# A change to a kernel

A Trainium2 kernel in raw Bass. Each change is traced through the code before it is run; then its result is given, and at the end why.

## The inputs

From the reference program:

~~~python
D_MODEL = 1024
BATCH = 1
SEQ = 128
DEPTH = 2
DEC_BATCH = 1
DEC_SEQ = 128
PAST_LEN = 128
GRID_W = 64
HEAD_DIM = 64
N_MOD = 6
RMS_EPS = 1e-6
N_ATTN_LAYERS = (DEPTH + 1) // 2
N_REC_LAYERS = DEPTH // 2
A_HEADS = D_MODEL // (2 * HEAD_DIM)
A_KV_HEADS = A_HEADS // 4
WINDOW = 128
ROPE_BASE = 10000.0
QBLK = 128
B_HEADS = D_MODEL // (2 * HEAD_DIM)
NA_ROWS = 8
NA_COLS = 16
C_DIM = D_MODEL // 2
C_SHORT = 3
C_EMB = 33
C_FFN = 64
HYENA_MIN_DECAY = math.log(1e-2) / 1.5
HYENA_MAX_DECAY = math.log(1e-2) / 0.3
D_KDIM = 128
D_VDIM = 128
D_HEADS = (D_MODEL // 2) // D_VDIM
D_CHUNK = 32
N_EXPERTS = 64
TOP_K = 8
D_EXPERT = 256
D_SHARED = 256
ROUTE_SCALE = 2.5
MOE_BLK = 128
A_Q = A_HEADS * HEAD_DIM
A_KV = A_KV_HEADS * HEAD_DIM
B_W = B_HEADS * HEAD_DIM
ATTN_SPLITS = (A_Q, A_KV, A_KV, B_W, B_W, B_W)
ATTN_IN = A_Q + 2 * A_KV + 3 * B_W
D_KTOT = D_HEADS * D_KDIM
D_VTOT = D_HEADS * D_VDIM
REC_SPLITS = (3 * C_DIM, D_KTOT, D_KTOT, D_KTOT, D_VTOT, D_VTOT)
~~~

The reference program's inputs, by name, type and shape:

~~~text
x_prompt: float32 [1, 128, 1024]
x_sample: float32 [1, 128, 1024]
cache_a_k: float32 [1, 1, 128, 2, 64]
cache_a_v: float32 [1, 1, 128, 2, 64]
cache_b_k: float32 [1, 1, 128, 8, 64]
cache_b_v: float32 [1, 1, 128, 8, 64]
state_d_fwd: float32 [1, 1, 4, 128, 128]
state_d_bwd: float32 [1, 1, 4, 128, 128]
c: float32 [1, 1024]
c_ctx: float32 [1024]
w_ada: float32 [2, 1024, 6144]
b_ada: float32 [2, 6144]
norm_mix: float32 [2, 1024]
norm_ffn: float32 [2, 1024]
w_in_attn: float32 [1, 1024, 2304]
w_out_attn: float32 [1, 1024, 1024]
sink_a: float32 [1, 8]
rpb_b: float32 [1, 8, 15, 31]
w_in_rec: float32 [1, 1024, 4096]
w_out_rec: float32 [1, 1024, 1024]
conv_w: float32 [1, 3, 1536]
conv_b: float32 [1, 1536]
filt_w1: float32 [1, 33, 64]
filt_b1: float32 [1, 64]
filt_w2: float32 [1, 64, 64]
filt_b2: float32 [1, 64]
filt_w3: float32 [1, 64, 64]
filt_b3: float32 [1, 64]
filt_freq: float32 [1, 64]
filt_w4: float32 [1, 64, 1024]
d_skip: float32 [1, 512]
lb_fwd: float32 [2, 512]
lb_bwd: float32 [2, 512]
norm_d: float32 [1, 128]
w_router: float32 [2, 1024, 64]
router_bias: float32 [2, 64]
w_gate: float32 [2, 64, 1024, 256]
w_up: float32 [2, 64, 1024, 256]
w_down: float32 [2, 64, 256, 1024]
ws_gate: float32 [2, 1024, 256]
ws_up: float32 [2, 1024, 256]
ws_down: float32 [2, 256, 1024]
final_norm: float32 [1024]
~~~

## The kernel

This version passes the check below. Parts that the changes do not touch are left out, as marked.

~~~python
from contextlib import ExitStack
import math
import numpy as np
import concourse.bass as bass
from concourse import mybir
F32 = mybir.dt.float32
BF16 = mybir.dt.bfloat16
I32 = mybir.dt.int32
U8 = mybir.dt.uint8
U32 = mybir.dt.uint32
ALU = mybir.AluOpType
ACT = mybir.ActivationFunctionType
AX = mybir.AxisListType.X
P = 128
D = 1024
KC = D // P
G = 2
NT = 4
# ... lines 19 to 21 left out
EPS = 1e-6
NE, FE = 64, 256
HD = 64
# ... lines 25 to 27 left out
GRID_W, NA_COLS = 64, 16
NHD = 4
# ... lines 30 to 34 left out
BIG = 1e30
# ... lines 36 to 40 left out
V = U // 2
def constants():
# ... lines 43 to 48 stand in the diff
        if back:
            u, x = P - 1 - u, P - 1 - x
        blocks = []
        for m in LEVELS:
            mid = (x // (2 * m)) * 2 * m + m
            blocks.append(np.where((x // m) % 2 == 1, (u >= mid) & (u <= x), (u > x) & (u < mid)))
        blocks.append(u <= x)
        return np.concatenate(blocks, axis=1)
# ... lines 57 to 78 left out
    pos = np.stack([t // GRID_W, t % GRID_W], axis=1)
# ... lines 80 to 82 left out
    cs = np.clip(col - NA_COLS // 2, 0, GRID_W - NA_COLS)
# ... lines 84 to 95 left out
    return (place, np.concatenate(list(out.values()), axis=1).astype(np.float32),
            np.concatenate(masks, axis=1).astype(np.float32))
def trunk_kernel(nc, A, out, place):
    stages = []
# ... lines 100 to 105 left out
    UNITS = [(0, True, hk, 0, 4) for hk in range(2)] + [(0, False, r, 0, 4) for r in range(2)]
    UNITS += [(1, True, hk, b, 2) for hk in range(2) for b in (0, 2)]
    UNITS += [(1, False, r, b, 2) for r in range(2) for b in (0, 2)]
    NU = len(UNITS)
# ... lines 110 to 122 left out
    for l in range(2):
        if l == 1:
            stages += [("hTmix1", 4)] + [(("gate", i, 1), 1) for i in range(8)]
            stages += [("proj1", 16), ("hyena", 6)]
            for g in range(G):
                stages += [(f"glaT{g}", 3)] + [(("E", g, n), 1) for n in range(8)]
                for lev in range(8):
                    stages += [(("S", g, lev), 1)]
                    stages += [(("E", g, 8 + 2 * lev + n), 1) for n in range(2)] if lev < 4 else []
# ... lines 132 to 143 stand in the diff
            return ctx.enter_context(nc.sbuf_tensor(name, shape, dt))
        def sem(name):
            return ctx.enter_context(nc.semaphore(name))
        ncst = max(b for _, b in place.values())
        cst = sb("cst", [P, ncst])
        lmask = sb("lmask", [P, 8 * P], U8)
        x = sb("x", [P, G, D])
        xn = sb("xn", [P, G, D])
        hT = sb("hT", [P, KC, G * P])
# ... lines 153 to 156 left out
        wk = big[:, 20480:32768]
        cvec = sb("cvec", [P, G, KC])
        csg = sb("csg", [P, G, KC])
        cT = sb("cT", [P, KC, ROWS])
        mod = sb("mod", [P, 2, 4, KC, G])
        gain = sb("gain", [P, 4, KC])
        bmod = sb("bmod", [P, 2, 4, KC])
        wr = sb("wr", [P, KC, NE])
# ... lines 165 to 168 left out
        gx = sb("gx", [P, G, NU_E])
        rkg = sb("rkg", [P, G, NU_E, 4], BF16)
        cnt = sb("cnt", [P, NE])
        top = sb("top", [P, 8])
        onehot = sb("onehot", [P, 2, G, 2, CAP], BF16)
        back = sb("back", [P, G * P], BF16)
        sl = sb("sl", [P, 2])
        eint = sb("eint", [P, NX], I32)
# ... lines 177 to 183 stand in the diff
        banks = [ctx.enter_context(nc.psum_tensor(f"bank{i}", [P, 512], F32)) for i in range(8)]
        def cs(name, a=0, n=None):
            lo, hi = place[name]
            return cst[:, lo + a:(lo + a + n if n is not None else hi)]
        ident = cs("ident")
# ... lines 189 to 192 left out
        first4 = wk[:, 8192:12288].rearrange("p (c n) -> p c n", c=KC)
# ... lines 194 to 198 left out
        pbuf = wk[:, 5760:6784].rearrange("p (a n) -> p a n", a=2)
        pTbuf = wk[:, 6784:7808].rearrange("p (a n) -> p a n", a=2)
# ... lines 201 to 206 stand in the diff
        shf = wk[:, 6144:8192].rearrange("p (b a n) -> p b a n", b=2, a=2)
        hyt = wk[:, 8192:10240].rearrange("p (g a n) -> p g a n", g=G, a=2)
        hyp = wk[:, 6144:6656]
        spec = sb("spec", [P, 3, 512])
# ... lines 211 to 219 left out
        E = wk[:, 0:8192].rearrange("p (r h l t) -> p r h l t", r=2, h=NHD, l=8)
# ... lines 221 to 224 left out
        QK = hT[:, :, :].rearrange("p (b a h) t -> p b a (h t)", b=2, a=2)
# ... lines 226 to 228 left out
        hg = wk[:, 7168:7168 + 2 * KC * P].rearrange("p (b c t) -> p b c t", b=2, c=KC)
# ... lines 230 to 234 left out
        pick = wk[:, 11712:12096].rearrange("p (r k e) -> p r k e", r=NX, k=3)
        pe1 = wk[:, 12096:12224].rearrange("p (r e) -> p r e", r=NX)
# ... lines 237 to 242 stand in the diff
        fng = wk[:, 2048:3072]
        mm_done = sem("mm_done")
        ev_done = sem("ev_done")
        cst0_in, cst_in = sem("cst0_in"), sem("cst_in")
        x_in = sem("x_in")
# ... lines 248 to 262 left out
        dve_step, act_step, pool_step = sem("dve_step"), sem("act_step"), sem("pool_step")
        c_sig, c_ready = sem("c_sig"), sem("c_ready")
# ... lines 265 to 270 stand in the diff
        sh_gu, sh_sg, sh_h, sh_y = (sem(f"sh_{k}") for k in ("gu", "sg", "h", "y"))
# ... lines 272 to 279 left out
        OV = [{k: sem(f"over{l}_{k}") for k in ("in", "gu", "sg", "step", "h", "y", "add")} for l in range(2)]
# ... lines 281 to 297 left out
        T = {k: n for n, k in enumerate(sequence)}
        order = [w_cols[name, l][i] for name, l, i in sequence]
        tile_job = []
        for name, l, i in sequence:
            if name == "ada":
                tile_job += [J["ada", i, l]]
# ... lines 304 to 310 stand in the diff
        def slot(n):
            if SLOT[n] == 3:
                return first4
            return wring[:, SLOT[n], :].rearrange("p (c n) -> p c n", c=KC)[:, :, 0:order[n].shape[2]]
        def tile_ready(eng, n):
            eng.wait_ge(wt_in[SLOT[n]], 16 * (USE[n] + 1))
        MB = [[banks[(J[f"pos{l}"] + 1 + i) % 8] for i in range(8)] for l in range(2)]
# ... lines 318 to 324 left out
        def fill(pe, j):
            if j >= 8:
                pe.wait_ge(ev_done, j - 7)
            return banks[j % 8]
        def take(eng, j):
            eng.wait_ge(mm_done, j + 1)
            if j:
                eng.wait_ge(ev_done, j)
            return banks[j % 8]
        def drained(eng, j):
            eng.wait_ge(ev_done, j + 1)
        def decayed(eng, lev, which, parts):
# ... lines 337 to 339 left out
            dst = QK[:, lev % 2, which, :].rearrange("p (h t) -> p h t", h=NHD)
            for src, r, k in parts:
                ins = eng.tensor_tensor(par(dst, k), par(glaT[:, src], k), par(E[:, r, :, lev - 1, :], k), ALU.mult)
# ... lines 343 to 345 left out
        def _(sp):
            sp.dma_start(cvec[:, 0, :], A["c_ctx"].rearrange("(p c) -> p c", c=KC)).then_inc(cvec_in, 16)
            sp.dma_start(cvec[:, 1, :], A["c"].rearrange("a (p c) -> (a p) c", c=KC)).then_inc(cvec_in, 16)
            def load_tiles(a, b, early=()):
                for n in range(a, b):
                    if BEFORE[n] is not None and BEFORE[n] not in early:
                        sp.wait_ge(mm_done, tile_job[BEFORE[n]] + 1)
                    sp.dma_start(slot(n), order[n]).then_inc(wt_in[SLOT[n]], 16)
                    if n == 0:
                        sp.dma_start(cst[:, 0:early_cst], A["cst"][:, 0:early_cst]).then_inc(cst0_in, 16)
                    if n == 1:
                        sp.dma_start(x[:, 0, :], A["x_prompt"][0]).then_inc(x_in, 16)
                        sp.dma_start(x[:, 1, :], A["x_sample"][0]).then_inc(x_in, 16)
                    if n == 4:
                        sp.dma_start(cst[:, early_cst:], A["cst"][:, early_cst:]).then_inc(cst_in, 16)
            def load_gate_up(k, wg, wu, s):
                for i, w in enumerate((wg, wu)):
                    sp.dma_start(gu_slot[k][:, i], w.rearrange("(p c) f -> p c f", c=KC)).then_inc(s, 16)
            def load_down(k, wd, s):
                sp.dma_start(d_slot[k], wd.rearrange("(p c) n -> p c n", c=2)).then_inc(s, 16)
            def of(w, l, e):
                return A[w][l, bass.ds(e, 1)].rearrange("a k n -> (a k) n") if not isinstance(e, int) else A[w][l, e]
# ... lines 368 to 374 stand in the diff
                for e in (1, 2, 3, 0):
                    if e == 0:
                        sp.wait_ge(sh_gu, l + 1)
                    load_gate_up(e, of("w_gate", l, e), of("w_up", l, e), gu_in[l][e])
                    if e == 0:
                        sp.wait_ge(sh_y, l + 1)
                    load_down(e, of("w_down", l, e), d_in[l][e])
                def load_pair(p, j, ids):
                    sp.wait_ge(gu_done, l * NP + p - 1)
                    for q in range(2):
                        load_gate_up(2 * j + q, of("w_gate", l, ids[q]), of("w_up", l, ids[q]), gu_in[l][2 * j + q])
                    sp.wait_ge(y_filled, 2 * (l * NP + p - 1))
# ... lines 387 to 391 left out
                sp.wait_ge(res_ready, l + 1)
                load_pair(NP - 1, 0, [sp.value_load(eint[0:1, r:r + 1], min_val=0, max_val=NE - 1) for r in range(NX)])
                sp.wait_ge(flag_ready, l + 1)
                ov = OV[l]
                with sp.If(sp.value_load(flagi[0:1, 0:1], min_val=0, max_val=1) > 0):
                    sp.wait_ge(gu_done, (l + 1) * NP)
                    sp.wait_ge(y_filled, 2 * (l + 1) * NP)
                    with sp.Fori(0, NE) as e:
                        sp.wait_ge(ov["y"], 4 * e)
                        load_gate_up(0, of("w_gate", l, e), of("w_up", l, e), ov["in"])
                        load_down(0, of("w_down", l, e), ov["in"])
                    sp.wait_ge(ov["y"], 4 * NE)
# ... lines 404 to 410 stand in the diff
                return src.unsqueeze(0).to_broadcast([P, n])
            pool.memset(cT[:, :, :], 0.0).then_inc(c_ready, 1)
            pool.memset(bkeep, 0.0).then_inc(row_zero, 1)
            for i, (w, l) in enumerate([("norm_mix", 0), ("norm_mix", 1), ("norm_ffn", 0), ("norm_ffn", 1)]):
                pool.dma_start(gain[:, i, :], A[w][l].rearrange("(p c) -> p c", c=KC)).then_inc(gain_in, 16)
            for l in range(2):
                for i, v in enumerate((0, 1, 3, 4)):
                    pool.dma_start(bmod[:, l, i, :], A["b_ada"][l, v * D:(v + 1) * D].rearrange("(p c) -> p c", c=KC)).then_inc(gain_in, 16)
# ... lines 419 to 438 left out
            pool.dma_start(wr[:, :, :], A["w_router"][0].rearrange("(p c) e -> p c e", c=KC)).then_inc(wr_in, 16)
            for h in range(8):
                for r in range(2):
                    src = bass.AP(A["rpb_b"].tensor, (h * 15 + 7 - r) * 31 + 15 - (GRID_W - 1), [[1, GRID_W], [31, 2], [1, GRID_W]])
                    pool.dma_start(nab_in[64 * r:64 * r + 64, h, :].rearrange("p (a k) -> p a k", a=2), src).then_inc(att_in, 16)
# ... lines 444 to 446 left out
            pool.dma_start(cv_b, A["cache_b_v"][0, 0].rearrange("t h d -> t (h d)")).then_inc(att_in, 16)
# ... lines 448 to 454 stand in the diff
            pool.dma_start(lb1[:, 0:512], row(A["lb_fwd"][1], 512)).then_inc(gla_in, 16)
# ... lines 456 to 460 left out
            for g in range(G):
                for b in range(3):
                    if n == 0:
                        drained(pool, J["proj1"] + 5)
# ... lines 465 to 473 left out
            def keys(g):
                for lev in range(1, 8):
                    if lev in (1, 5):
                        drained(pool, J["E", g, 7 if lev == 1 else 15])
                    if lev >= 3:
                        pool.wait_ge(mm_done, J["S", g, lev - 2] + 1)
                    decayed(pool, lev, 1, ((1, 0, 0), (2, 1, 1))).then_inc(k_ready, 1)
            keys(0)
            for r, o in enumerate(("new_d_fwd", "new_d_bwd")):
                drained(pool, J["tailS"] + r)
                pool.dma_start(out[o][0, 0].rearrange("h k v -> k h v"),
# ... lines 485 to 491 stand in the diff
                pool.dma_start(out[o][0], fin[:, g, :]).then_inc(y_out, 16)
            pool.wait_ge(kv_out, 64)
            pool.wait_ge(st_out, 32)
# ... lines 495 to 510 stand in the diff
                for g in range(G):
                    bk = fill(pe, j + g)
                    for c in range(KC):
                        mm = pe.matmul(bk[:, 0:w.shape[2]], hT[:, c, g * P:(g + 1) * P], w[:, c, :],
                                       start=(c == 0), stop=(c == KC - 1))
                    mm.then_inc(mm_done, 1)
            def project(stage, l, name, last_stage):
                drained(pe, last_stage)
                for i in range(len(w_cols[name, l])):
                    project_tile(J[stage] + 2 * i, T[name, l, i])
# ... lines 521 to 678 left out
            def gla(g):
# ... lines 680 to 723 left out
                mm.then_inc(mm_done, 1)
                if g == 0:
                    for r in range(2):
                        pe.matmul(fill(pe, J["tailE"] + r)[:, :], cs("tail", r * P, P), pr[:, CF + r * 512:CF + r * 512 + 512],
                                  start=True, stop=True).then_inc(mm_done, 1)
                    for r in range(2):
                        pe.wait_ge(ko_ready, r + 1)
                        bk = fill(pe, J["tailS"] + r)
                        for h in range(NHD):
# ... lines 733 to 746 stand in the diff
                        bk = fill(pe, J[f"tok{l}"] + 2 * g + half)
                        for i in range(4):
                            mm = pe.transpose(bk[:, i * P:(i + 1) * P], hT[:, 4 * half + i, g * P:(g + 1) * P], ident)
                        mm.then_inc(mm_done, 1)
            def positions(l):
                pe.wait_ge(mask_ready, l + 1)
                bk = fill(pe, J[f"pos{l}"])
                before, ones = cs("tail", P, P), cs("ones")
# ... lines 755 to 758 left out
                pe.matmul(bk[:, 2 * NE:3 * NE], ones, sel[:, 1, :], start=False, stop=True).then_inc(mm_done, 1)
            def dense_half(w2, bk):
                for f in range(2):
                    for c in range(KC):
                        w = w2[:, c, :].rearrange("p (j f) -> p f j", f=2)[:, f, :]
                        mm = pe.matmul(bk[:, f * 256:(f + 1) * 256], w, hT[:, c, :], start=(c == 0), stop=(c == KC - 1))
                return mm
            def dense_down(wd, outs, done, each):
                for i in range(4):
                    g, half = i // 2, i % 2
                    for f in range(2):
                        mm = pe.matmul(outs[i][:, :], hbd[:, f * 256 + g * P:f * 256 + (g + 1) * P],
                                       wd[:, f, half * 512:(half + 1) * 512], start=(f == 0), stop=(each and f == 1))
# ... lines 772 to 778 stand in the diff
                dense_half(gu_slot[0][:, 1], MB[l][2]).then_inc(sh_gu, 1)
            def shared_down(l):
                pe.wait_ge(sh_h, l + 1)
                pe.wait_ge(d_in[l][0], 16)
                pe.wait_ge(ev_done, J[f"pos{l}"] + 1)
                dense_down(d_slot[0], ACC[l], sh_y, False)
            def experts(l):
# ... lines 786 to 864 left out
                with pe.If(pe.value_load(flagi[0:1, 0:1], min_val=0, max_val=1) > 0):
                    pe.wait_ge(acc_read, l + 1)
                    with pe.Fori(0, NE) as e:
# ... lines 868 to 872 left out
                        pe.wait_ge(ov["add"], 4 * e)
                        dense_down(d_slot[0], ACC[l], ov["y"], True)
            for l in range(2):
                if l == 0:
                    before_attention()
                    attention()
                    ready = lambda g: drained(pe, AJ["v", NU - 1])
                else:
                    transposes("hTmix1", xn, lambda g: pe.wait_ge(xn_ready, 4 + g + 1))
                    kept_gates()
                    project("proj1", 1, "in", J["hTmix1"] + 3)
                    hyena()
                    gla(0)
# ... lines 886 to 894 stand in the diff
                experts(l)
        @block.scalar
        def _(act):
            steps = [0]
            def link(ins):
                steps[0] += 1
                ins.then_inc(act_step, 1)
# ... lines 902 to 930 stand in the diff
            def oT(l):
                for g in range(G):
                    for half in range(2):
                        j = J[f"oT{l}"] + 2 * g + half
                        bk = take(act, j)
                        act.activation(hT[:, 4 * half:4 * half + 4, g * P:(g + 1) * P],
                                       bk[:, :].rearrange("p (c t) -> p c t", c=4), ACT.Copy).then_inc(ev_done, 1)
            def softmaxes():
                for kind, u in ATT:
# ... lines 940 to 950 left out
                    for i in range(n):
                        a = act.activation(pbuf[:, u % 2, i * w:(i + 1) * w], bk[:, i * w:(i + 1) * w], ACT.Exp,
                                           bias=s[:, 1, i:i + 1], accum_out=s[:, 2, i:i + 1])
# ... lines 954 to 974 left out
            def gla(g):
# ... lines 976 to 978 left out
                for n in range(16):
                    i, r, h = n // 8, n // 4 % 2, n % 4
                    bk = take(act, J["E", g, n])
                    act.activation(E[:, r, h, 4 * i:4 * i + 4, :].rearrange("p l t -> p (l t)"), bk[:, :],
                                   ACT.Exp).then_inc(ev_done, 1)
                if g == 0:
                    for r in range(2):
                        bk = take(act, J["tailE"] + r)
                        act.activation(QK[:, 1, r, :], bk[:, :], ACT.Exp).then_inc(ev_done, 1)
                    for r in range(2):
# ... lines 989 to 997 stand in the diff
            def tokens(l):
                for n in range(4):
                    act.wait_ge(mm_done, J[f"tok{l}"] + n + 1)
                    bk = banks[(J[f"tok{l}"] + n) % 8]
                    act.activation(xb[:, n // 2, 0, 4 * (n % 2):4 * (n % 2) + 4, :].rearrange("p c t -> p (c t)"), bk[:, :],
                                   ACT.Copy).then_inc(split_ready, 1)
            def dense_sigmoid(s, bk):
                act.activation(sgd, bk[:, :], ACT.Sigmoid).then_inc(s, 1)
            def experts(l):
# ... lines 1007 to 1010 left out
                def half_a(p, b):
                    after(act, hga_filled, base + p + 1)
                    act.activation(hg[:, b, 0:4, :], tb[:, :].rearrange("p (c t) -> p c t", c=4), ACT.Copy).then_inc(hga_ev, 1)
# ... lines 1014 to 1016 left out
                def top_parts(p):
                    after(act, sl_ready, base + p + 1)
                    for half in range(2):
                        after(act, y_filled, 2 * (base + p) + half + 1)
                        act.activation(ysp[:, 0, half * 512:(half + 1) * 512], yb[half][:, :], ACT.Copy,
                                       scale=sl[:, 1:2]).then_inc(y1_ready, 1)
# ... lines 1023 to 1048 left out
            act.wait_ge(cvec_in, 32)
            act.activation(csg[:, :, :], cvec[:, :, :], ACT.Sigmoid).then_inc(c_sig, 1)
# ... lines 1051 to 1057 stand in the diff
                            act.wait_ge(farg_ready, i + 1)
                            act.activation(fact[:, 3, :], fact[:, 0, :], ACT.Sin).then_inc(hf_ready, 1)
                        elif kind == "spec":
                            copy_job(J["spec", i, 0], spec[:, i, :])
                        elif kind == "in" and i == 0:
                            for g in range(G):
                                bk = take(act, J["in", 0, 0] + g)
                                act.activation(proj[:, g, 0:512].rearrange("p (h k d) -> p k h d", k=2, d=HD),
                                               bk[:, :].rearrange("p (k h d) -> p k h d", k=2, d=HD), ACT.Copy).then_inc(ev_done, 1)
# ... lines 1067 to 1071 left out
                else:
# ... lines 1073 to 1077 left out
                    gla(0)
                    act.wait_ge(st_out, 32)
# ... lines 1080 to 1088 stand in the diff
            sumsq(9)
        @block.vector
        def _(dve):
            steps = [0]
            def link(ins):
                steps[0] += 1
                ins.then_inc(dve_step, 1)
                dve.wait_ge(dve_step, steps[0])
            def norm(n):
# ... lines 1098 to 1104 stand in the diff
                    dve.tensor_scalar(xn[:, g, :], x[:, g, :], st[:, 4 + g:5 + g], None, ALU.mult).then_inc(xn_ready, 1)
                else:
# ... lines 1107 to 1112 stand in the diff
            def ada_gate(i, l):
                bk = take(dve, J["gate", i, l])
                half, g = i // 2 % 2, i % 2
                c = slice(half * 512, (half + 1) * 512)
                if l == 0:
                    dve.wait_ge(brow_in, 32)
                    dve.tensor_tensor(gates[:, g, i // 4, c], bk[:, :], brow[i // 4][:, c], ALU.add).then_inc(ev_done, 1)
                else:
                    dve.tensor_copy(gates[:, g, i // 4, c], bk[:, :]).then_inc(ev_done, 1)
            def ada_mod(i, l):
                j = J["mod", i, l]
                for h in range(2):
                    bk = take(dve, j + h)
                    src = bk[:, :].rearrange("p (c q r) -> p c r q", c=4, q=NT)[:, :, 0:G, :]
                    dve.tensor_reduce(mod[:, l, i, 4 * h:4 * h + 4, :], src, AX, ALU.add).then_inc(ev_done, 1)
                dve.wait_ge(gain_in, 16 * 12)
                drained(dve, j + 1)
# ... lines 1130 to 1132 left out
                if i % 2:
# ... lines 1134 to 1136 left out
                    dve.sem_inc(mod_ready, 1)
            def before_attention():
                for kind, i in PRE:
                    if kind == "ada":
                        ada_tile(i)
                    else:
                        ada_mod(i, 0)
# ... lines 1144 to 1149 stand in the diff
                    elif kind == "gate":
                        ada_gate(i, 0)
                    elif kind == "mod":
                        ada_mod(i, 0)
                    elif kind == "filt":
                        filter_layer(i)
                    elif kind == "filtw":
# ... lines 1157 to 1208 left out
            def attention():
# ... lines 1210 to 1236 left out
                def values(u):
                    g, is_a, half, b0, n = UNITS[u]
                    bk = take(dve, AJ["v", u])
                    dst = xn[:, g, 0:512].rearrange("p (k b d) -> p k b d", k=2, d=HD)[:, half, b0:b0 + n, :] if is_a else \
# ... lines 1241 to 1243 left out
                for kind, u in ATT:
                    if kind == "s":
                        scores(u)
                    elif kind == "t":
                        bk = take(dve, AJ["t", u])
                        if u >= 2:
                            dve.wait_ge(mm_done, AJ["v", u - 2] + 1)
                        dve.tensor_copy(pTbuf[:, u % 2, :], bk[:, :]).then_inc(ev_done, 1)
# ... lines 1252 to 1254 left out
                    elif kind == "mod":
                        ada_mod(u, 1)
                    elif kind == "keep":
                        dve.wait_ge(bkeep_in, 64)
                        bk = take(dve, J["keep", u, 1])
                        r = slice(2 * ROWS * u, 2 * ROWS * (u + 1))
# ... lines 1261 to 1276 stand in the diff
                    ins = dve.max(out=best[:, g, :], in_=bi[:, g, :])
                link(ins)
                for g in range(G):
                    ins = dve.match_replace(out=sel[:, g, :], in_to_replace=best[:, g, :], in_values=bi[:, g, :], imm_value=-BIG)
                link(ins)
# ... lines 1282 to 1287 left out
                for g in range(G):
                    ins = dve.tensor_scalar(gx[:, g, 0:NE], gx[:, g, 0:NE], st[:, 12 + g:13 + g], 2.5, ALU.mult, ALU.mult)
# ... lines 1290 to 1301 left out
                link(dve.scalar_tensor_tensor(out=key, in0=key, scalar=1001.0, in1=cs("slot", 0, 3 * NE), op0=ALU.mult, op1=ALU.subtract))
# ... lines 1303 to 1318 left out
                link(dve.tensor_tensor(prod[:, :, 0, :], pe1, cs("slot", 0, NE).unsqueeze(1).to_broadcast([P, NX, NE]), ALU.mult))
# ... lines 1320 to 1322 left out
                link(dve.tensor_copy(rkg[:, :, :, 0], cs("tok").unsqueeze(2).to_broadcast([P, G, NU_E])))
# ... lines 1324 to 1345 left out
            def experts(l):
# ... lines 1347 to 1349 left out
                    dve.tensor_tensor(onehot[:, b], cs("slot", 0, CAP).unsqueeze(1).unsqueeze(1).to_broadcast([P, G, 2, CAP]),
                                      s1[:, :, bass.ds(e, 2)].unsqueeze(3).to_broadcast([P, G, 2, CAP]), ALU.is_equal).then_inc(oh_ready, 1)
# ... lines 1352 to 1360 left out
                def turned(p):
# ... lines 1362 to 1364 left out
                    for q in range(2):
                        r = slice(CAP * q, CAP * (q + 1))
                        a = 256 + 4 * q
                        ins = dve.tensor_scalar(sl[r, 1:2], tb[r, a + 1:a + 2], tb[r, a + 2:a + 3], tb[r, a + 3:a + 4], ALU.add, ALU.add)
                    ins.then_inc(sl_ready, 1)
                def low_parts(p):
# ... lines 1371 to 1375 left out
                    dve.tensor_scalar(back[:, :], cs("slot"), sl[:, 0:1], None, ALU.is_equal)
                    for half in range(2):
                        h = slice(half * 512, (half + 1) * 512)
                        after(dve, y2_ready, 2 * (base + p) + half + 1)
                        ins = dve.tensor_tensor(ysp[:, 2, h], rem[:, h], ysp[:, 1, h], ALU.subtract)
# ... lines 1381 to 1407 left out
                for g in range(G):
                    for half in range(2):
                        h = slice(half * 512, (half + 1) * 512)
                        tmp = xn[:, g, h]
                        ins = dve.tensor_tensor(tmp, acc[2 * g + half][:, :], gates[:, g, 1, h], ALU.mult)
# ... lines 1413 to 1420 left out
            def overflow(l):
                ov = OV[l]
                dve.wait_ge(flag_ready, l + 1)
                with dve.If(dve.value_load(flagi[0:1, 0:1], min_val=0, max_val=1) > 0):
# ... lines 1425 to 1445 left out
                    with dve.Fori(0, NE) as e:
                        dense_hidden(ov["sg"], e + 1, ov["step"], 5 * e + n + 1, ov["h"], MB[l][0], MB[l][1])
                        for i in range(4):
                            g, half = i // 2, i % 2
                            h = slice(half * 512, (half + 1) * 512)
                            tmp = xn[:, 0, 512:1024]
# ... lines 1452 to 1513 left out
            def gla(g):
# ... lines 1515 to 1537 left out
                if g == 1:
                    dve.wait_ge(mm_done, J["S", 1, 7] + 1)
                    for r in range(2):
                        ins = dve.tensor_tensor(QK[:, 0, r, :].rearrange("p (h t) -> p h t", h=NHD), glaT[:, 0],
# ... lines 1542 to 1555 left out
                dve.tensor_scalar(ms, ms, 1.0 / P, EPS, ALU.mult, ALU.add).then_inc(oss_ready, 1)
# ... lines 1557 to 1565 left out
            for g in range(G):
                dve.tensor_tensor(cT[:, :, g], cvec[:, g, :], csg[:, g, :], ALU.mult).then_inc(c_ready, 1)
            for l in range(2):
                if l == 0:
                    before_attention()
                    rope()
                    attention()
# ... lines 1573 to 1586 stand in the diff
                experts(l)
            norm(8)
            norm(9)
# ... lines 1590 to 1615 left out
~~~

## The check

Each version is built for the chip and then run in the instruction-level simulator with its race detector on. The run must end, and the outputs must be finite and agree with the reference within bounds. A version can fail by a data race, a semaphore race, a deadlock, NaN or inf, wrong values, a read of memory that it has not written, or a refusal by the build. The simulator fills memory that was never written with NaN and refuses most reads of bytes that still belong to an earlier tile. The race detector takes semaphore waits and drains, with what follows from them, as order. Queue order serves between TensorE's matmuls and transposes, except in the row-tile case below; on another engine it does not order a compute instruction's write after an earlier compute instruction's read, whatever the distance. It also counts as data races, when nothing orders them, two engines on one PSUM bank and 32-partition quadrant, reads included; two matmuls from different row tiles of one tiling mode into one bank and quadrant; and two Pool instructions in which different Q7 cores both read or both write the same 16 partitions, the cores being counted from each operand's start partition. A wait on an engine's compute instruction covers its earlier compute instructions. Most reads of SBUF or PSUM bytes last written under another tensor's name are refused, padding included.

## Change 1, to the kernel above

~~~diff
--- before.py
+++ after.py
@@ -43,6 +43,7 @@
     t = np.arange(P)
     out = {}
     out["ident"] = np.eye(P)
+    out["pair"] = (t % NE)[:, None] == np.arange(NE)[None, :]
     out["fold"] = (t % ROWS)[:, None] == np.arange(ROWS)[None, :]
     def exponents(back):
         u, x = t[:, None], t[None, :]
@@ -132,12 +133,15 @@
                 stages += [(f"glaO{g}", 1)]
                 if g == 0:
                     stages += [("tailE", 2), ("tailS", 2)]
-        stages += [(f"oT{l}", 4), (f"out{l}", 4), (f"hTffn{l}", 4), (f"route{l}", 2), (f"tok{l}", 4), (f"pos{l}", 1)]
+        stages += [(f"oT{l}", 4), (f"outA{l}", 3), (f"hA{l}", 2), (f"outB{l}", 1)]
+        stages += [(("route", 0, l), 1), (f"hB{l}", 2), (("route", 1, l), 1), (f"rsum{l}", 2), (f"tok{l}", 4), (f"pos{l}", 1)]
     J, n_jobs = {}, 0
     for name, n in stages:
         J[name] = n_jobs
         n_jobs += n
     AJ = {(kind, u): J[kind, u, 1] for kind, u in ATT}
+    OUT = [(0, 0), (1, 0), (0, 1), (1, 1)]
+    OJ = [[J[f"outA{l}"], J[f"outA{l}"] + 1, J[f"outA{l}"] + 2, J[f"outB{l}"]] for l in range(2)]
     ctx = ExitStack()
     with ctx:
         def sb(name, shape, dt=F32):
@@ -177,7 +181,6 @@
         flagi = sb("flagi", [P, 1], I32)
         st = sb("st", [P, 32])
         sink = sb("sink", [P, 8])
-        att_st = sb("att_st", [P, NU, 6, 4])
         fsm = sb("fsm", [64, 4])
         nd = sb("nd", [P, P])
         gsave = sb("gsave", [P, 512])
@@ -201,6 +204,7 @@
         ck_a, cv_a = wk[:, 7808:7936], wk[:, 7936:8064]
         ck_b, cv_b = wk[:, 8064:8576], wk[:, 8576:9088]
         nab = wk[:, 9088:10112].rearrange("p (h k) -> p h k", h=8)
+        att_st = wk[:, 11264:11264 + NU * 24].rearrange("p (u k n) -> p u k n", u=NU, k=6)
         nab_in = wk[:, 10240:11264].rearrange("p (h k) -> p h k", h=8)
         PQA, PQB, SQA, SQR, SQB, PKB, SKB, CKB, PKA, SKA, CKA = 0, 4, 8, 12, 16, 20, 24, 28, 32, 33, 34
         convw = wk[:, 0:6144].rearrange("p (a n) -> p a n", a=4)
@@ -237,6 +241,7 @@
         split = xn
         prod = xn[:, 1, 0:2 * NX * NE].rearrange("p (r g e) -> p r g e", r=NX, g=G)
         rem = xn[:, 0, :]
+        lt = wk[:, 7168:7168 + G * P].rearrange("p (g t) -> p g t", g=G)
         hbd = wk[:, 9984:10496]
         sgd = wk[:, 10496:11008]
         fin = wk[:, 0:2048].rearrange("p (g n) -> p g n", g=G)
@@ -265,6 +270,7 @@
         mod_ready, row_zero, selg_ready = sem("mod_ready"), sem("row_zero"), sem("selg_ready")
         ssq_ready, ms_ready, rt_ready = sem("ssq_ready"), sem("ms_ready"), sem("rt_ready")
         xn_ready, x_ready = sem("xn_ready"), sem("x_ready")
+        xa_ready, half_ready = sem("xa_ready"), sem("half_ready")
         rot_ready, nab_ready = sem("rot_ready"), sem("nab_ready")
         negm_ready, exp_ready, o_ready = sem("negm_ready"), sem("exp_ready"), sem("o_ready")
         split_ready, tok_ready, mask_ready = sem("split_ready"), sem("tok_ready"), sem("mask_ready")
@@ -304,7 +310,7 @@
             elif name == "in":
                 tile_job += [J["proj1"] + 2 * i + 1 if l else J["in", i, 0] + 1]
             else:
-                tile_job += [J[f"out{l}"] + 2 * i + 1]
+                tile_job += [OJ[l][2 + i]]
         SLOT = [0, 1, 2, 3] + [(n - 4) % 3 for n in range(4, len(order))]
         USE = [SLOT[:n].count(SLOT[n]) for n in range(len(order))]
         BEFORE = [max([m for m in range(n) if SLOT[m] == SLOT[n]], default=None) for n in range(len(order))]
@@ -368,7 +374,7 @@
             for l in range(2):
                 load_tiles(T["in", 1, 3] if l else 0, T["out", l, 1] + 1)
                 sp.wait_ge(mm_done, tile_job[T["out", l, 1]] + 1)
-                sp.wait_ge(x_ready, 2 * l + 1)
+                sp.wait_ge(xa_ready, 3 * (l + 1))
                 sp.wait_ge(kv_out, 64)
                 load_gate_up(0, A["ws_gate"][l], A["ws_up"][l], gu_in[l][0])
                 load_down(0, A["ws_down"][l], d_in[l][0])
@@ -404,7 +410,7 @@
                 if l == 0:
                     sp.wait_ge(gu_done, (l + 1) * NP)
                     load_tiles(T["in", 1, 0], T["in", 1, 3], early=range(T["in", 1, 0]))
-                    sp.wait_ge(x_ready, 2)
+                    sp.wait_ge(x_ready, 1)
         @block.gpsimd
         def _(pool):
             def row(src, n):
@@ -448,7 +454,7 @@
             drained(pool, J["in", 4, 0] + 1)
             for o, lo, n in (("new_a_k", KA, 128), ("new_a_v", VA, 128), ("new_b_k", KB, 512), ("new_b_v", VB, 512)):
                 pool.dma_start(out[o][0, 0].rearrange("t h d -> t (h d)"), proj[:, 0, lo:lo + n]).then_inc(kv_out, 16)
-            pool.wait_ge(x_ready, 2)
+            pool.wait_ge(x_ready, 1)
             pool.dma_start(wr[:, :, :], A["w_router"][1].rearrange("(p c) e -> p c e", c=KC)).then_inc(wr_in, 16)
             pool.dma_start(lb0[:, 0:512], row(A["lb_fwd"][0], 512)).then_inc(gla_in, 16)
             pool.dma_start(lb0[:, 512:1024], row(A["lb_bwd"][0], 512)).then_inc(gla_in, 16)
@@ -485,7 +491,7 @@
                                QK[:, 0, r, :].rearrange("p (h v) -> p h v", h=NHD)).then_inc(st_out, 16)
             pool.wait_ge(st_out, 32)
             keys(1)
-            pool.wait_ge(x_ready, 4)
+            pool.wait_ge(x_ready, 2)
             pool.dma_start(fng, row(A["final_norm"], D)).then_inc(fn_in, 16)
             for g, o in enumerate(("y_prompt", "y_sample")):
                 pool.wait_ge(xn_ready, 9 + g)
@@ -495,16 +501,28 @@
             pool.wait_ge(y_out, 32)
         @block.tensor
         def _(pe):
+            def turn_group(j0, v, g):
+                for half in range(2):
+                    bk = fill(pe, j0 + half)
+                    for i in range(4):
+                        mm = pe.transpose(bk[:, i * P:(i + 1) * P], v[:, g, :].rearrange("p (k c) -> p c k", c=KC)[:, 4 * half + i, :], ident)
+                    mm.then_inc(mm_done, 1)
             def transposes(stage, src, ready):
                 for g in range(G):
                     ready(g)
-                    for half in range(2):
-                        j = J[stage] + 2 * g + half
-                        bk = fill(pe, j)
-                        for i in range(4):
-                            v = src[:, g, :].rearrange("p (k c) -> p c k", c=KC)[:, 4 * half + i, :]
-                            mm = pe.transpose(bk[:, i * P:(i + 1) * P], v, ident)
-                        mm.then_inc(mm_done, 1)
+                    turn_group(J[stage] + 2 * g, src, g)
+            def project_out(l):
+                drained(pe, J[f"oT{l}"] + 3)
+                for k, (half, g) in enumerate(OUT):
+                    if k == 3:
+                        pe.wait_ge(xn_ready, 4 * l + 3)
+                        turn_group(J[f"hA{l}"], xn, 0)
+                    tile_ready(pe, T["out", l, half])
+                    bk = fill(pe, OJ[l][k])
+                    for c in range(KC):
+                        mm = pe.matmul(bk[:, :], hT[:, c, g * P:(g + 1) * P], slot(T["out", l, half])[:, c, :],
+                                       start=(c == 0), stop=(c == KC - 1))
+                    mm.then_inc(mm_done, 1)
             def project_tile(j, n):
                 tile_ready(pe, n)
                 w = slot(n)
@@ -733,14 +751,19 @@
                             c = slice(h * P, (h + 1) * P)
                             mm = pe.matmul(bk[:, c], pr[:, r * 512 + h * P:r * 512 + (h + 1) * P], v[:, c], start=True, stop=True)
                         mm.then_inc(mm_done, 1)
-            def route(l):
-                drained(pe, J[f"hTffn{l}"] + 3)
+            def route(g, l):
+                drained(pe, (J[f"hA{l}"], J[f"hB{l}"])[g] + 1)
                 pe.wait_ge(wr_in, 16 * (l + 1))
-                for g in range(G):
-                    bk = fill(pe, J[f"route{l}"] + g)
-                    for c in range(KC):
-                        mm = pe.matmul(bk[:, 0:NE], hT[:, c, g * P:(g + 1) * P], wr[:, c, :], start=(c == 0), stop=(c == KC - 1))
-                    mm.then_inc(mm_done, 1)
+                bk = fill(pe, J["route", g, l])
+                for c in range(KC):
+                    h = NE * (c % 2)
+                    mm = pe.matmul(bk[h:h + NE, 0:P], wr[:, c, :], hT[:, c, g * P:(g + 1) * P], start=(c < 2), stop=(c >= KC - 2))
+                mm.then_inc(mm_done, 1)
+            def route_sums(l):
+                for g in range(G):
+                    drained(pe, J["route", g, l])
+                    bk = fill(pe, J[f"rsum{l}"] + g)
+                    pe.matmul(bk[:, 0:NE], lt[:, g, :], cs("pair"), start=True, stop=True).then_inc(mm_done, 1)
             def tokens(l):
                 for g in range(G):
                     for half in range(2):
@@ -772,7 +795,7 @@
                     if each or i == 3:
                         mm.then_inc(done, 1)
             def shared_gate_up(l):
-                drained(pe, J[f"route{l}"] + 1)
+                drained(pe, J[f"rsum{l}"] + 1)
                 pe.wait_ge(gu_in[l][0], 32)
                 dense_half(gu_slot[0][:, 0], MB[l][1])
                 positions(l)
@@ -886,9 +909,12 @@
                     gla(1)
                     ready = lambda g: pe.wait_ge(o_ready, g + 1)
                 transposes(f"oT{l}", xn, ready)
-                project(f"out{l}", l, "out", J[f"oT{l}"] + 3)
-                transposes(f"hTffn{l}", xn, lambda g: pe.wait_ge(xn_ready, 4 * l + 2 + g + 1))
-                route(l)
+                project_out(l)
+                route(0, l)
+                pe.wait_ge(xn_ready, 4 * l + 4)
+                turn_group(J[f"hB{l}"], xn, 1)
+                route(1, l)
+                route_sums(l)
                 tokens(l)
                 shared_gate_up(l)
                 shared_down(l)
@@ -902,29 +928,37 @@
                 act.wait_ge(act_step, steps[0])
             def sumsq(n):
                 g = n % 2
-                act.wait_ge(x_ready, n // 2) if n >= 2 else act.wait_ge(x_in, 32)
                 if n >= 8:
-                    dst = fin[:, g, :]
+                    act.wait_ge(x_ready, 2)
+                elif n in (2, 6):
+                    act.wait_ge(xa_ready, 3 * (n // 4) + 1)
+                elif n >= 4:
+                    act.wait_ge(x_ready, n // 4)
                 else:
-                    dst = xn[:, g, :]
-                if 2 <= n < 8:
-                    stage = ["", "out0", "hTffn0", "out1"][n // 2]
-                    act.wait_ge(mm_done, J[stage] + 4)
+                    act.wait_ge(x_in, 32)
+                dst = fin[:, g, :] if n >= 8 else xn[:, g, :]
+                if n in (2, 6):
+                    act.wait_ge(mm_done, J[f"oT{n // 4}"] + 4)
+                elif n in (4, 5):
+                    act.wait_ge(mm_done, J["hB0"] + 2)
                 act.activation(dst, x[:, g, :], ACT.Square, accum_out=st[:, 2 * g:2 * g + 1]).then_inc(ssq_ready, 1)
+                root(n)
+            def root(n):
+                g = n % 2
                 act.wait_ge(ms_ready, n + 1)
                 act.activation(st[:, 2 * g + 1:2 * g + 2], st[:, 2 * g:2 * g + 1], ACT.Sqrt).then_inc(rt_ready, 1)
-            def to_hT(stage, l, which):
+            def sumsq_half(l, half):
+                act.wait_ge(xa_ready, 3 * l + 2 + half)
+                c = slice(half * 512, half * 512 + 512)
+                act.activation(xn[:, 1, c], x[:, 1, c], ACT.Square,
+                               accum_out=(st[:, 14:15], st[:, 2:3])[half]).then_inc((half_ready, ssq_ready)[half], 1)
+            def to_hT(j0, l, which, g):
                 act.wait_ge(mod_ready, 2 * l + which + 1)
-                for g in range(G):
-                    for half in range(2):
-                        j = J[stage] + 2 * g + half
-                        bk = take(act, j)
-                        for i in range(4):
-                            c = 4 * half + i
-                            a = act.activation(hT[:, c, g * P:(g + 1) * P], bk[:, i * P:(i + 1) * P], ACT.Identity,
-                                               bias=mod[:, l, 2 * which, c, g:g + 1],
-                                               scale=mod[:, l, 2 * which + 1, c, g:g + 1])
-                        a.then_inc(ev_done, 1)
+                bk = take(act, j0)
+                for c in range(4):
+                    a = act.activation(hT[:, c, g * P:(g + 1) * P], bk[:, c * P:(c + 1) * P], ACT.Identity,
+                                       bias=mod[:, l, 2 * which, c, g:g + 1], scale=mod[:, l, 2 * which + 1, c, g:g + 1])
+                a.then_inc(ev_done, 1)
             def copy_job(j, dst, n=512):
                 bk = take(act, j)
                 act.activation(dst, bk[:, 0:n], ACT.Copy).then_inc(ev_done, 1)
@@ -989,9 +1023,12 @@
                         copy_job(J["tailS"] + r, QK[:, 0, r, :])
                 act.wait_ge(oss_ready, g + 1)
                 act.activation(st[:, 8 + 4 * g:12 + 4 * g], st[:, 16 + 4 * g:20 + 4 * g], ACT.Sqrt).then_inc(oms_ready, 1)
-            def route(l):
-                for g in range(G):
-                    bk = take(act, J[f"route{l}"] + g)
+            def route(g, l):
+                bk = take(act, J["route", g, l])
+                act.activation(lt[:, g, :], bk[:, 0:P], ACT.Copy).then_inc(ev_done, 1)
+            def route_sums(l):
+                for g in range(G):
+                    bk = take(act, J[f"rsum{l}"] + g)
                     if l:
                         act.wait_ge(tok_ready, 4)
                     act.activation(rt[:, g, 0, :], bk[:, 0:NE], ACT.Sigmoid).then_inc(ev_done, 1)
@@ -1051,7 +1088,8 @@
             for l in range(2):
                 sumsq(4 * l)
                 sumsq(4 * l + 1)
-                to_hT(f"hTmix{l}", l, 0)
+                for g in range(G):
+                    to_hT(J[f"hTmix{l}"] + 2 * g, l, 0, g)
                 if l == 0:
                     for kind, i in MID:
                         if kind == "filt":
@@ -1080,9 +1118,15 @@
                     gla(1)
                 oT(l)
                 sumsq(4 * l + 2)
-                sumsq(4 * l + 3)
-                to_hT(f"hTffn{l}", l, 1)
-                route(l)
+                sumsq_half(l, 0)
+                to_hT(J[f"hA{l}"], l, 1, 0)
+                route(0, l)
+                sumsq_half(l, 1)
+                root(4 * l + 3)
+                act.activation(st[:, 15:16], cvec[:, 0, 0:1], ACT.Sigmoid)
+                to_hT(J[f"hB{l}"], l, 1, 1)
+                route(1, l)
+                route_sums(l)
                 tokens(l)
                 experts(l)
             sumsq(8)
@@ -1098,7 +1142,10 @@
                 g = n % 2
                 s = st[:, 2 * g:2 * g + 1]
                 dve.wait_ge(ssq_ready, n + 1)
-                dve.tensor_scalar(s, s, 1.0 / D, EPS, ALU.mult, ALU.add).then_inc(ms_ready, 1)
+                if n in (3, 7):
+                    dve.scalar_tensor_tensor(out=s, in0=s, scalar=1.0 / D, in1=st[:, 14:15], op0=ALU.mult, op1=ALU.add).then_inc(ms_ready, 1)
+                else:
+                    dve.tensor_scalar(s, s, 1.0 / D, EPS, ALU.mult, ALU.add).then_inc(ms_ready, 1)
                 dve.wait_ge(rt_ready, n + 1)
                 link(dve.reciprocal(st[:, 4 + g:5 + g], st[:, 2 * g + 1:2 * g + 2]))
                 if n < 8:
@@ -1107,6 +1154,16 @@
                     dve.wait_ge(fn_in, 16)
                     dve.scalar_tensor_tensor(out=fin[:, g, :], in0=x[:, g, :], scalar=st[:, 4 + g:5 + g], in1=fng,
                                              op0=ALU.mult, op1=ALU.mult).then_inc(xn_ready, 1)
+            def to_hT(j, l, which, g):
+                dve.wait_ge(mm_done, j + 1)
+                bk = banks[j % 8]
+                for i in range(4):
+                    c = 4 + i
+                    if i == 3:
+                        dve.wait_ge(ev_done, j)
+                    ins = dve.tensor_scalar(hT[:, c, g * P:(g + 1) * P], bk[:, i * P:(i + 1) * P], mod[:, l, 2 * which + 1, c, g:g + 1],
+                                            mod[:, l, 2 * which, c, g:g + 1], ALU.mult, ALU.add)
+                ins.then_inc(ev_done, 1)
             def ada_tile(i):
                 bk = take(dve, J["ada", i, 0])
                 dve.tensor_copy(ab[i // 2 % 2][:, i % 2 * 512:i % 2 * 512 + 512], bk[:, :]).then_inc(ev_done, 1)
@@ -1144,6 +1201,8 @@
                     if kind == "mod" and i == 0:
                         norm(0)
                         norm(1)
+                for g in range(G):
+                    to_hT(J["hTmix0"] + 2 * g + 1, 0, 0, g)
                 for kind, i in MID:
                     if kind == "ada":
                         ada_tile(i)
@@ -1261,16 +1320,29 @@
                         dve.tensor_tensor(gsave[r, :], bk[r, :], bkeep[r, :], ALU.add).then_inc(ev_done, 1)
             def add_out(l):
                 drained(dve, J["gate", 7, l])
-                for i in range(4):
-                    bk = take(dve, J[f"out{l}"] + i)
-                    g, c = i % 2, slice((i // 2) * 512, (i // 2) * 512 + 512)
-                    tmp = wk[:, i * 512:(i + 1) * 512]
+                for k, (half, g) in enumerate(OUT):
+                    if k == 3:
+                        to_hT(J[f"hA{l}"] + 1, l, 1, 0)
+                    bk = take(dve, OJ[l][k])
+                    c = slice(half * 512, half * 512 + 512)
+                    tmp = wk[:, k * 512:(k + 1) * 512]
                     dve.tensor_tensor(tmp, bk[:, :], gates[:, g, 0, c], ALU.mult).then_inc(ev_done, 1)
-                    drained(dve, J[f"out{l}"] + i)
-                    link(dve.tensor_tensor(x[:, g, c], x[:, g, c], tmp, ALU.add))
-                dve.sem_inc(x_ready, 1)
+                    drained(dve, OJ[l][k])
+                    ins = dve.tensor_tensor(x[:, g, c], x[:, g, c], tmp, ALU.add)
+                    if k == 0:
+                        link(ins)
+                        continue
+                    ins.then_inc(xa_ready, 1)
+                    dve.wait_ge(xa_ready, 3 * l + k)
+                    if k == 1:
+                        norm(4 * l + 2)
+                    if k == 2:
+                        dve.wait_ge(half_ready, l + 1)
+                        link(dve.tensor_scalar(st[:, 14:15], st[:, 14:15], 1.0 / D, EPS, ALU.mult, ALU.add))
+                norm(4 * l + 3)
+                to_hT(J[f"hB{l}"] + 1, l, 1, 1)
             def top8(l):
-                drained(dve, J[f"route{l}"] + 1)
+                drained(dve, J[f"rsum{l}"] + 1)
                 sc, bi, best = rt[:, :, 0, :], rt[:, :, 1, :], st[:, 16:32].rearrange("p (g n) -> p g n", g=G)
                 link(dve.tensor_tensor(bi, sc, rbias[:, l, :].unsqueeze(1).to_broadcast([P, G, NE]), ALU.add))
                 for g in range(G):
@@ -1573,14 +1645,14 @@
                 else:
                     norm(4)
                     norm(5)
+                    for g in range(G):
+                        to_hT(J["hTmix1"] + 2 * g + 1, 1, 0, g)
                     kept_gates()
                     hyena()
                     gla_gates()
                     gla(0)
                     gla(1)
                 add_out(l)
-                norm(4 * l + 2)
-                norm(4 * l + 3)
                 top8(l)
                 tokens(l)
                 positions(l)
~~~

### Trace

1. Hunks in order.
- Constants gain `pair` [128, 64].
- Job stages become outA 3, hA 2, outB 1, route 1, hB 2, route 1, rsum 2; `OUT` and `OJ` are new.
- `att_st` moves into `wk[:, 11264:]`; `lt` is added at `wk[:, 7168:7424]`.
- Semaphores `xa_ready` and `half_ready` appear; `tile_job` for out tiles and the `x_ready` counts (SP, Pool) change.
- PE gains `turn_group`, `project_out`, a column-tiled `route` and `route_sums`.
- ACT gains `root`, `sumsq_half`, a one-bank `to_hT`, `route`, `route_sums` and a dummy Sigmoid into `st[:, 15:16]`.
- DVE gains `to_hT`, the reordered `add_out`, and a `norm` form for n = 3 and 7.

2. `pair` is 1 where t % 64 == e. It adds 64 fp32 columns, 256 B per partition. The removed `att_st` tensor was NU*24*4 with NU = 4 + 8 = 12, or 1152 B, so space falls. PE first reads `pair` after attention; the constants arrive near weight tiles 0 and 4. The line setting `early_cst` is left out.

3. Does `att_st` collide? It covers 11264 to 11552 of `wk`, after `nab_in` (ends 11264) and before `pick` (11712). `first4` (8192:12288) covers it, but holds only weight tile 3, used early by PE. DVE waits on later `mm_done` values before the scores. `4` by `6` by 12 gives 288 columns, as sliced. Some `wk` views are left out, so only the printed ones clear it.

4. Do `lt` bytes collide? Layer 0 had `pTbuf` at 6784:7808 and layer 1 had `E` at 0:8192. ACT writes `lt` only after `take(act, J["route", g, l])`, whose PE job follows attention's last v job or the last S job. The latter waits for the keys, so Pool's reads of `E` are covered. Afterwards `hg` reuses 7168. ACT's `half_a` waits for `hga_filled`, raised by PE after the rsum matmuls. Both sides are ordered.

5. Route arithmetic. For c = 0, 2, 4, 6 the output is partitions 0:64, and for odd c 64:128. `start=(c < 2)` opens one group in each half, and `stop=(c >= KC - 2)` ends them at c = 6 and 7. Could the start at c = 1 wipe the bits of c = 0? The Trainium skill's page on PSUM gives the zero region as the bank times the written quadrants: quadrants 0-1 against 2-3, so neither clears the other. Both use all 128 rows, hence one row tile. ACT copies 128 written partitions. Then `lt[:, g, :]` as stationary operand gives token t, expert e the sum of rows e and 64 + e, exactly the full contraction.

6. `add_out` and `xa_ready`, layer l. k = 0 is (half 0, g 0), closed by `link`. k = 1 completes g 0 and makes 3l+1, awaited by `sumsq(4l+2)`. k = 2 makes 3l+2, awaited by `sumsq_half(l, 0)`; k = 3 makes 3l+3, awaited by half 1 and SP. SP's load thus follows the adds' reads of `tmp` in `wk[:, 0:2048]`. The counts match at l = 0 (1, 2, 3) and l = 1 (4, 5, 6).

7. Can the engines lock each other? DVE at k = 1 enters `norm(4l+2)`, which needs ACT's `ssq_ready`; ACT needs `xa_ready` 3l+1 and `mm_done` at `J["oT"]+4`, both already met. PE before k = 3 waits `xn_ready` 4l+3, raised by that norm. DVE at k = 2 waits `half_ready`; ACT raises it after `xa_ready` 3l+2, which precedes the wait. ACT then takes hA, with ev_done complete through the three outA jobs. DVE takes hA+1 after ACT, then outB. ACT's `route(0)` takes its job after outB is evacuated. `sumsq_half(l, 1)` raises `ssq_ready` to 4l+4, DVE answers `ms_ready`, ACT `rt_ready`. PE then passes `xn_ready` 4l+4 and issues hB. No cycle appears, and job order equals PE issue order.

8. Is `hT` overwritten while PE reads it? During outB (k = 3) PE reads `hT` columns 128:256. The hA evacuations write columns 0:128, last read by k = 0 and 1, before hA in PE's queue; `mm_done` covers them. hB writes 128:256 after `mm_done` passes outB. ACT writes c 0..3 and DVE c 4..7, so they never meet. They read banks j and j+1, different banks.

9. `ev_done` order under DVE's `to_hT`: three reads start before `dve.wait_ge(ev_done, j)`, but only the fourth instruction, after that wait, increments. A later `drained` therefore covers ACT's half as well. Does DVE see its own `mod` bytes? The Trainium skill's VectorE page warns that a pointer scalar written just before can be read stale. Lines of `ada_mod` are left out, but `dve.sem_inc(mod_ready, 1)` publishes the bytes to ACT. A queue increment is no completion signal, so the passing version must already have waited on completion there. For hA and hB many `link` waits intervene.

10. Statistics. `st[:, 14]` holds half 0's sum, scaled to s/D + EPS and linked. Then norm(3) forms s1/D + st14: one EPS, the full mean. Columns 14 and 15 are also gla's Sqrt outputs (12:16 for g = 1). DVE's reads of those precede `o_ready`, PE's oT and hence `xa_ready`, which ACT awaits. The dummy Sigmoid reads `cvec`, loaded at the start, and nothing reads its result.

11. Does ACT clobber `xn` under the oT transposes? `sumsq(2)` and `(6)` wait `J["oT"]+4` on `mm_done`, and `sumsq_half` follows them. For n = 4 and 5 the wait is hB0+2, past the last transposes. The `prod` and `split` aliases come after top8's `drained(rsum+1)`, past hB too.

12. Weight tiles: half 0 is last read by k = 2 (`OJ[l][2]`), half 1 by k = 3; `tile_job` says so. `x_ready` now counts one per layer: waits of 1 and 2 replace 2 and 4 in SP, Pool and `sumsq`; any unseen increment is assumed to be the expert end's only.

13. MoE banks: MB[l][1] and [2] are the banks of jobs pos-6 and pos-5, now rsum 0 and 1, and `shared_gate_up` drains rsum+1 before writing them. tok and pos keep their distances.

14. No fault emerges. The riskiest new access is the hA write of `hT` while outB still runs; `mm = pe.matmul(bk[:, :], hT[:, c, g * P:(g + 1) * P], ...` with g = 1 closes it. Remaining doubt lies in unprinted `wk` views beside `att_st`. The forecast is a pass.

Verdict before the run: it passes the check (chance of passing: 80 in 100).

### Result

The version passed the check. It also gave the right result on a Trainium2 chip.

## Why change 1 passed

A near version failed with a data race:

~~~text
RaceCondition: Single-core race (core 0)
READ(st) without proper synchronization with prior op WRITE(st) which is Activation instruction #93, but this READ is only synchronized with Activation instructions through #92.
Prior Instruction I-4110 : ACT Activation wait:S[ms_ready]>=4 out=[dt.float32@st_set+3:[[32, 128], [1, 1]]] in=[dt.float32@st_set+2:[[32, 128], [1, 1]], 0, 1, 0] func=ActivationFunctionType.Sqrt  update:S[rt_ready]++1
Current Instruction I-4111 : ACT Activation out=[dt.float32@st_set+15:[[32, 128], [1, 1]]] in=[dt.float32@st_set+3:[[32, 128], [1, 1]], 0, 1, 0] func=ActivationFunctionType.Sigmoid 
~~~

From that version to this one (the hunks that bear on the fault; 5 others are left out):

~~~diff
--- before.py
+++ after.py
@@ -1122,10 +1120,10 @@
                 sumsq(4 * l + 2)
                 sumsq_half(l, 0)
-                to_hT(J[f"hA{l}"], l, 1, 0, 4 * l + 3)
+                to_hT(J[f"hA{l}"], l, 1, 0)
                 route(0, l)
                 sumsq_half(l, 1)
                 root(4 * l + 3)
-                act.activation(st[:, 15:16], st[:, 3:4], ACT.Sigmoid)
-                to_hT(J[f"hB{l}"], l, 1, 1, 4 * l + 4)
+                act.activation(st[:, 15:16], cvec[:, 0, 0:1], ACT.Sigmoid)
+                to_hT(J[f"hB{l}"], l, 1, 1)
                 route(1, l)
                 route_sums(l)
~~~

The easiest break is the dummy `act.activation(st[:, 15:16], cvec[:, 0, 0:1], ACT.Sigmoid)`, issued directly after `root(4 * l + 3)`. That `root` ends in a Sqrt writing `st[:, 3:4]`, and its `rt_ready` increment is awaited by DVE, not by ACT. Here the Sigmoid reads `cvec`, written only by SP's two DMAs and covered by `act.wait_ge(cvec_in, 32)`. No printed ACT line reads a Sqrt output, and no printed line reads column 15 for a result.

The near version read `st[:, 3:4]`. Its message names the pair: I-4110, the Sqrt into `st_set+3` under `ms_ready>=4` (n = 3, layer 0), and I-4111, the Sigmoid reading `st_set+3`, synchronized only through Activation #92 while the write is #93. The rule, from the message and the check, is that an ACT read needs a wait or an explicit drain covering the earlier ACT write. The Trainium skill's VectorE page agrees in kind: it reports a ScalarE accumulator output read stale as the next op's scale. What the near version does on a chip is not run; its Sigmoid result is unused in the printed lines.

The rest holds too: route halves lie in different quadrants, and DVE's `to_hT` increments `ev_done` only after `dve.wait_ge(ev_done, j)`.

The trace in hindsight. The forecast was right. Recounted: NU = 12, 288 columns, `xa_ready` 3l+1 to 3l+3, `ssq_ready` 4l+4, MB banks pos-6 and pos-5 as rsum 0 and 1.

Step 10 met the deciding operand with "The dummy Sigmoid reads `cvec`, loaded at the start", but did not test it against the Sqrt just before it on ACT, the place where the near version failed. Step 14 named the `hT` write as the riskiest instead.

Steps 2, 3, 4, 9 and 12 leaned on left-out lines: `early_cst`, other `wk` views, the S jobs' waits, `ada_mod`, and unseen `x_ready` increments. Step 9's "must already have waited" was inference. The run raised no fault at any of these.

To carry over. When an activation is added only for its side effect, check whether its input was written by the instruction just before it on the same engine, and whether that engine waits for that write.
